# A change to a kernel

A Trainium2 kernel in raw Bass. Each change is traced through the code before it is run; then its result is given, and at the end why.

## The inputs

From the reference program:

~~~python
D_MODEL = 1024
BATCH = 1
SEQ = 512
DEPTH = 1
DEC_BATCH = 8
DEC_SEQ = 1
PAST_LEN = 4096
PAGE_SIZE = 128
MLA_HEADS = 8
MLA_NOPE = 64
MLA_ROPE = 32
MLA_V = 64
KV_RANK = 128
ROPE_THETA = 10000.0
FOX_HEADS = 8
FOX_DIM = 64
D_MIX = MLA_HEADS * MLA_V + FOX_HEADS * FOX_DIM
Q_BLOCK = 128
SPLITS = (MLA_HEADS * MLA_NOPE, MLA_HEADS * MLA_ROPE, KV_RANK, MLA_ROPE,
          FOX_HEADS * FOX_DIM, FOX_HEADS * FOX_DIM, FOX_HEADS * FOX_DIM, FOX_HEADS)
D_IN_PROJ = MLA_HEADS * (MLA_NOPE + MLA_ROPE) + KV_RANK + MLA_ROPE + 3 * FOX_HEADS * FOX_DIM + FOX_HEADS
PEER_HEADS = 8
PEER_KEYS = 128
PEER_EXPERTS = PEER_KEYS * PEER_KEYS
PEER_DKEY = 256
PEER_TOPK = 16
PEER_BLOCK = 128
NORM_EPS = 1e-6
NEG_INF = -1e30
kernel_name = 'hybrid_mla_fox_peer_step'
~~~

The reference program's inputs, by name, type and shape:

~~~text
x_prompt: float32 [1, 512, 1024]
x_sample: float32 [8, 1, 1024]
cache_mla_latent: float32 [1, 320, 128, 128]
cache_mla_kpe: float32 [1, 320, 128, 32]
cache_fox_k: float32 [1, 320, 128, 8, 64]
cache_fox_v: float32 [1, 320, 128, 8, 64]
cache_fox_logf: float32 [1, 320, 128, 8]
page_table: int32 [8, 32]
g_attn: float32 [1, 1024]
w_in: float32 [1, 1024, 2472]
b_forget: float32 [1, 8]
g_q_nope: float32 [1, 64]
g_q_pe: float32 [1, 32]
g_ckv: float32 [1, 128]
g_k_pe: float32 [1, 32]
w_ukv: float32 [1, 128, 1024]
g_k_nope: float32 [1, 64]
g_fox_q: float32 [1, 64]
g_fox_k: float32 [1, 64]
g_out_mla: float32 [1, 512]
g_out_fox: float32 [1, 512]
w_o: float32 [1, 1024, 1024]
g_ffn: float32 [1, 1024]
w_peer_q: float32 [1, 1024, 2048]
peer_sub_keys: float32 [1, 8, 2, 128, 128]
peer_u: float32 [1, 16384, 1024]
peer_v: float32 [1, 16384, 1024]
~~~

## The kernel

This version passes the check below. Parts that the changes do not touch are left out, as marked.

~~~python
from contextlib import ExitStack
import numpy as np
import concourse.bass as bass
from concourse import mybir
ALU = mybir.AluOpType
ACT = mybir.ActivationFunctionType
AX = mybir.AxisListType
F32 = mybir.dt.float32
U32 = mybir.dt.uint32
I32 = mybir.dt.int32
P = 128
D = 1024
DC = D // P
T = 512
NB = T // P
BD = 8
# ... lines 17 to 19 left out
H = 8
# ... lines 21 to 28 left out
WIN = 2472
PHEADS = 8
NHP = 2 * PHEADS
TOPK = 16
SLOTS = PHEADS * TOPK
EPS = 1e-6
S_MLA = float(KM) ** -0.5
S_FOX = float(FD) ** -0.5
NEG = -1e30
RING = 8
# ... lines 39 to 45 stand in the diff
TAIL_QPE, TAIL_CKV, TAIL_KPE, TAIL_F = 0, 256, 384, 416
TAIL = 424
G_QN, G_QPE, G_CKV, G_KPE, G_KN, G_FQ, G_FK, G_BF = 0, 64, 96, 224, 256, 320, 384, 448
GS = 456
C_ID, C_MASK, C_TRI, C_ONES, C_COS, C_SIN, C_DIM, C_IOTA, C_END = 0, 128, 256, 384, 512, 592, 672, 706, 722
E_HM, E_BT, E_B, E_VE, E_PAR, E_MOD, E_END = 0, 256, 384, 392, 1416, 1418, 1420
def build(nc, x_prompt, x_sample, w_in, w_k, w_v, w_kT, w_o, w_q, sub_keys, gains, g_cols, g_ffn, consts, dec_consts,
          pages, page_rows, kt_pool, kpe_pool, vn_pool, logf_pool, peer_u, peer_v,
          y_prompt, y_sample, lat_p, kpe_p, fk_p, fv_p, lf_p, lat_s, kpe_s, fk_s, fv_s, lf_s):
    ctx = ExitStack()
    with ctx:
# ... lines 57 to 67 left out
        def part(kib, n):
            a = int(kib * KB)
            return arena[:, a:a + n]
# ... lines 71 to 91 left out
        qpT = part(128, NHP * P).rearrange("p (g t) -> p g t", g=NHP)
        qrows = part(64, NHP * P)
        skT = part(136, NHP * P).rearrange("p (g k) -> p g k", g=NHP)
        sc = part(160, 3 * NHP * P).rearrange("p (i g k) -> p i g k", i=3, g=NHP)
# ... lines 96 to 116 left out
        qpT8 = part(22.5, 8 * BD).rearrange("p (h b) -> p h b", h=8)
        WO_S = [16, 20, 24, 32, 36, 40, 44, 48]
        wo_s = [part(k, D) for k in WO_S]
        WQ_S = [160, 168, 176, 0, 8, 52, 60, 144]
        wq_s = [part(k, 2048) for k in WQ_S]
        skT_s = part(152, 2048).rearrange("p (g k) -> p g k", g=NHP)
        oX = part(83, 512)
        qrow = oX
        oL = part(85, 128)
# ... lines 126 to 132 stand in the diff
        oY = part(89, 512)
        pself = part(86, P)[0:BD, :]
        LG = part(168, PAST)
        lgf = dsm[:, 320:352]
        lgi = dsm[:, 352:384].bitcast(U32)
        prow = dsm[:, 384:416].bitcast(I32)
        Wd = W32[:, :, :, :].rearrange("p j c m -> p j (c m)")[:, :, 0:1024:33]
        SCB = [6, 7, 6, 7]
        QKB = [7, 0, 1, 2, 3, 4, 5, 6]
# ... lines 142 to 157 left out
        eidf = ckvn
        lf = sb("lf", [P, 5, H])
        fz = sb("fz", [P, 4, H])
# ... lines 161 to 164 left out
        gate = sb("gate", [P, 2, SLOTS])
        acc = sb("acc", [P, SLOTS])
        ckvT = acc
        topv = sb("topv", [P, NHP, TOPK])
        topi = sb("topi", [P, NHP, TOPK], U32)
        topf = sb("topf", [P, NHP, TOPK])
# ... lines 171 to 174 left out
        ps = ctx.enter_context(nc.psum_tensor("ps", [P, 8, 512], F32))
        ident = con[:, C_ID:C_ID + P]
# ... lines 177 to 236 left out
        gexp_in = sem("gexp_in")
        gexp_out = sem("gexp_out")
        top_done = sem("top_done")
        top_half = sem("top_half")
        idx_ps = sem("idx_ps")
# ... lines 242 to 255 left out
        gates_done = sem("gates_done")
# ... lines 257 to 288 left out
        v_in = sem("v_in")
        sx_in = sem("sx_in")
        swo_in = sem("swo_in")
        swq_in = sem("swq_in")
        d_sb = sem("d_sb")
        soft_max = sem("soft_max")
        soft_exp = sem("soft_exp")
        lg_in = sem("lg_in")
        pd_ps = sem("pd_ps")
        pd_done = sem("pd_done")
# ... lines 299 to 304 stand in the diff
            r = n // KU + 1
            return 128 * r if n < NU else 128 * (NU // KU) + 64 * (r - NU // KU)
        def v_row(b, k):
            return 2 * P * b + P + k + (BD * (k >= SU_AT) + BD * (k >= SV_AT) if b == NB - 1 else 0)
        SU_ROW = 2 * P * (NB - 1) + P + SU_AT
        SV_ROW = 2 * P * (NB - 1) + P + SV_AT + BD
        def gcol(i):
            return 32 * (i % 4) + i // 4
        @block.sync
        def _(sp):
# ... lines 315 to 324 left out
            for t, b in enumerate(ORDER):
                n = ROWS[b]
# ... lines 327 to 341 left out
                if b == SBLK:
# ... lines 343 to 377 left out
            def load_unit(n):
# ... lines 379 to 381 left out
                for j in range(4):
                    e = i * 8 + par * 4 + j
                    pg = sp.value_load(ptab[0:1, e:e + 1], min_val=0, max_val=kt_pool.shape[0] - 1)
                    src = kt_pool if n < NU else vn_pool
                    sp.dma_start(kbuf[:, slot, j, :], src[bass.ds(pg, 1), :, :]
# ... lines 387 to 413 left out
            sp.dma_start(skT_s, sub_keys).then_inc(ssk_in, 16)
# ... lines 415 to 419 left out
        def _(pool):
# ... lines 421 to 431 left out
            for b in range(NB):
# ... lines 433 to 447 left out
                for k in range(P):
                    if b == NB - 1 and k == SU_AT:
                        pool.wait_ge(idxT_done, NB + 1)
                        for i in range(BD):
                            pool.wait_ge(v_used, P * b + k - RING + i + 1)
                            gather(peer_u, idxS[:, i:i + 1], SU_ROW + i)
                    if b == NB - 1 and k == SV_AT:
                        for i in range(BD):
                            pool.wait_ge(v_used, P * b + k - RING + i + 1)
# ... lines 457 to 463 stand in the diff
                    else:
                        pool.wait_ge(u_used, P * (b + 1) + k - RING + 1)
                    gather(peer_v, idxT[:, gcol(k):gcol(k) + 1], v_row(b, k))
        @block.scalar
        def _(act):
            steps = [0, 0, 0]
            LN_EXP = "natural_log_exp_and_others"
            act.preload_act_table_set(LN_EXP)
            def step(ins):
                steps[0] += 1
                ins.then_inc(a_step, 1)
                act.wait_ge(a_step, steps[0])
            def rms(n, k):
# ... lines 477 to 479 left out
                nc.scalar.activation(r0v[0:n, 0:k], lnv[0:n, 0:k], ACT.Exp, scale=-0.5).then_inc(rms_out, 1)
            def x_squares(t):
                m = ROWS[ORDER[t]]
# ... lines 483 to 487 left out
            for t in range(2):
                x_squares(t)
                rms(ROWS[ORDER[t]], 1)
            for t, b in enumerate(ORDER):
                n = ROWS[b]
                vb = b if b < NB else 0
                for k, i in enumerate(PROJ_ORDER):
# ... lines 495 to 509 left out
                step(nc.scalar.activation(fz[0:n, 2, :], fz[0:n, 1, :], ACT.Exp, scale=-1.0))
                nc.scalar.activation(fz[0:n, 3, :], fz[0:n, 2, :], ACT.Ln, bias=1.0).then_inc(fexp_done, 1)
# ... lines 512 to 523 left out
                if b == SBLK:
                    continue
                for gi in range(0, 8, 2):
                    act.wait_ge(qk_ps, 8 * b + gi + 1)
                    kd = KM if gi % 4 < 2 else KF
                    src = ps[0:kd, QKB[gi], :].rearrange("p (h t) -> p h t", h=4)
                    h0 = 4 * (gi % 4)
                    dst = QT[0:kd, h0:h0 + 4, :] if gi < 4 else KT[0:kd, h0:h0 + 4, b * P:(b + 1) * P]
                    nc.scalar.activation(dst, src, ACT.Copy).then_inc(qk_even, 1)
# ... lines 533 to 539 left out
                for hh in range(16):
# ... lines 541 to 543 left out
                    nc.scalar.activation(Pm[:, hh % 2, 0:w], ps[:, 2 + hh % 2, 0:w], ACT.Exp,
# ... lines 545 to 554 left out
                act.wait_ge(o_ps, 16 * (b + 1))
                for i in range(2):
                    last = nc.scalar.activation(sq[:, i * 512:(i + 1) * 512], mx[:, i * 512:(i + 1) * 512],
                                                ACT.Square, accum_out=ssa[:, 1 + i:2 + i])
                last.then_inc(sumsq, 1)
                rms(P, 2)
            def rows_to_ps(b):
                act.wait_ge(xn2_done, b + 1)
                for i in range(2):
# ... lines 564 to 572 stand in the diff
            for b in range(NB):
                if b == 0:
                    h_square(0)
                    rms(P, 1)
                if b == 1:
                    for a in range(1, NB):
                        h_square(a)
                    rms(P, NB - 1)
                    gate_exp(0)
# ... lines 582 to 633 left out
            def score_units(units):
                for n in units:
# ... lines 636 to 651 left out
                    if t == 3:
# ... lines 653 to 655 left out
                        nc.scalar.activation(r0d[:, c % 2, :], r0d[:, c % 2, :], ACT.Exp,
# ... lines 657 to 682 left out
            nc.scalar.activation(SA, SA, ACT.Exp, bias=dsm[:, 34:35], scale=-1.0, accum_out=dsm[:, 36:37])
            nc.scalar.activation(dsm[:, 35:36], dsm[:, 32:33], ACT.Exp, bias=dsm[:, 34:35]).then_inc(soft_exp, 1)
# ... lines 685 to 699 left out
                                 accum_out=ssa[0:BD, 2:3]).then_inc(sumsq, 1)
            rms(BD, 2)
            act.wait_ge(s_h, 1)
            nc.scalar.activation(mxs[0:BD, :], hs[0:BD, :], ACT.Square, accum_out=ssa[0:BD, 3:4]).then_inc(sumsq, 1)
            rms(BD, 1)
            act.wait_ge(s_tr, 2)
            nc.scalar.activation(xTs, ps[:, 7, 0:64].rearrange("p (c t) -> p c t", c=DC), ACT.Copy).then_inc(s_xT, 1)
            act.wait_ge(s_q, 1)
            for j in range(4):
# ... lines 709 to 715 stand in the diff
            act.preload_act_table_set("gelu_and_others")
            act.wait_ge(s_u, BD)
            nc.scalar.activation(acc[:, 0:BD], acc[:, 0:BD], ACT.Gelu).then_inc(gelu_done, 1)
            act.wait_ge(ys_done, 1)
            act.dma_start(y_sample, hs[0:BD, :]).then_inc(stored, 16)
            store_y(3)
        @block.vector
        def _(dve):
            count = {"step": 0, "rms": 0, "ssq": 0, "sq": 0}
# ... lines 725 to 729 left out
            def step(ins):
                dve.wait_ge(v_step, after(ins))
            def rms(n, k):
# ... lines 733 to 736 left out
                step(V_.tensor_scalar(tv[0:n, 0:k], tv[0:n, 0:k], -0.5, 1.5, ALU.mult, ALU.add))
                step(V_.tensor_tensor(rv[0:n, 0:k], tv[0:n, 0:k], r0v[0:n, 0:k], ALU.mult))
            def rms_of(n, src, dim, squares=1):
                count["ssq"] += squares
                dve.wait_ge(sumsq, count["ssq"])
                V_.tensor_scalar(ssv[0:n, 0:src.shape[1]], src, 1.0 / dim, EPS, ALU.mult, ALU.add).then_inc(rms_in, 1)
                rms(n, src.shape[1])
            def heads(ap, n, h=H):
                return ap.rearrange("p (h d) -> p h d", h=h)
            def bc(ap, n, h, d):
                return ap.unsqueeze(2).to_broadcast([n, h, d])
            def gb(a, n, h, d):
                return gs[0:n, a:a + d].unsqueeze(1).to_broadcast([n, h, d])
# ... lines 750 to 754 left out
            def x_mean(t):
                m = ROWS[ORDER[t]]
                count["ssq"] += 1
                dve.wait_ge(sumsq, count["ssq"])
                V_.tensor_scalar(ssv[0:m, 0:1], ssa[0:m, 0:1], 1.0 / D, EPS, ALU.mult, ALU.add).then_inc(rms_in, 1)
            def x_scale(t):
                m = ROWS[ORDER[t]]
                rms(m, 1)
                V_.tensor_scalar(hb[0:m, :], hb[0:m, :], rv[0:m, 0:1], None, ALU.mult).then_inc(x_norm, 1)
            def x_gain(t):
                m = ROWS[ORDER[t]]
                dve.wait_ge(x_tr, t + 1)
                for i in range(2):
                    last = V_.tensor_tensor(xnT[:, 4 * i:4 * i + 4, 0:m],
                                            ps[:, 6 + i, 0:4 * m].rearrange("p (c t) -> p c t", c=4),
                                            gT[:, 4 * i:4 * i + 4].unsqueeze(2).to_broadcast([P, 4, m]), ALU.mult)
# ... lines 771 to 776 left out
            for t, b in enumerate(ORDER):
                n = ROWS[b]
# ... lines 779 to 782 left out
                for i in range(3):
                    V_.tensor_reduce(ssv[0:n, 8 * i:8 * i + 8], heads(sq[0:n, 512 * i:512 * i + 512], n),
                                     AX.X, ALU.add)
                V_.tensor_reduce(ssv[0:n, 24:32], heads(sq[0:n, 1536:1792], n), AX.X, ALU.add)
                V_.tensor_reduce(ssv[0:n, 32:33], sq[0:n, 1792:1920], AX.X, ALU.add)
                step(V_.tensor_reduce(ssv[0:n, 33:34], sq[0:n, 1920:1952], AX.X, ALU.add))
                step(V_.tensor_tensor(ssv[0:n, :], ssv[0:n, :], con[0:n, C_DIM:C_DIM + 34], ALU.mult))
                V_.tensor_scalar(ssv[0:n, :], ssv[0:n, :], EPS, None, ALU.add).then_inc(rms_in, 1)
                step(V_.tensor_tensor(fz[0:n, 0, :], ps[0:n, 4, TAIL_F:TAIL], gs[0:n, G_BF:G_BF + H], ALU.add))
                V_.scalar_tensor_tensor(fz[0:n, 1, :], fz[0:n, 0, :], -1.0, fz[0:n, 0, :], ALU.mult,
# ... lines 793 to 805 left out
                V_.tensor_tensor(pe9[0:n, 0:8, :], heads(ps[0:n, 4, 0:256], n), bc(rv[0:n, 24:32], n, H, RP), ALU.mult)
                V_.tensor_scalar(pe9[0:n, 8, :], ps[0:n, 4, TAIL_KPE:TAIL_F], rv[0:n, 33:34], None, ALU.mult)
                V_.tensor_tensor(q3[:, :, 0:NOPE], heads(ps[0:n, 0, :], n), bc(rv[0:n, 0:8], n, H, NOPE), ALU.mult)
                V_.tensor_tensor(q3f[0:n, :, 0:FD], heads(ps[0:n, 1, :], n), bc(rv[0:n, 8:16], n, H, FD), ALU.mult)
                step(V_.tensor_tensor(k3f[0:n, :, 0:FD], heads(ps[0:n, 2, :], n), bc(rv[0:n, 16:24], n, H, FD), ALU.mult))
# ... lines 811 to 815 left out
                cos = con[0:n, C_COS + 16 * b:C_COS + 16 * b + 16].unsqueeze(1).to_broadcast([n, 9, 16])
                sin = con[0:n, C_SIN + 16 * b:C_SIN + 16 * b + 16].unsqueeze(1).to_broadcast([n, 9, 16])
# ... lines 818 to 820 left out
                step(V_.tensor_tensor(rp9[0:n, :, 0:16], rt[0:n, 0], rt[0:n, 1], ALU.subtract))
                V_.tensor_tensor(rt[0:n, 0], x1, sin, ALU.mult)
                step(V_.tensor_tensor(rt[0:n, 1], x2, cos, ALU.mult))
                V_.tensor_tensor(rp9[0:n, :, 16:32], rt[0:n, 0], rt[0:n, 1], ALU.add).then_inc(rp_done, 1)
                dve.wait_ge(fexp_done, t + 1)
                V_.scalar_tensor_tensor(lf[0:n, b, :], fz[0:n, 0, :], 0.0, fz[0:n, 3, :], ALU.min,
                                        ALU.subtract).then_inc(lf_done, 1)
                count["sq"] += 1
                dve.wait_ge(sq_done, count["sq"])
                step(V_.tensor_reduce(ssv[0:n, 0:8], heads(sq[0:n, 0:512], n), AX.X, ALU.add))
                V_.tensor_scalar(ssv[0:n, 0:8], ssv[0:n, 0:8], 1.0 / NOPE, EPS, ALU.mult, ALU.add).then_inc(rms_in, 1)
                rms(n, 8)
                step(V_.tensor_tensor(k3[:, :, 0:NOPE], heads(ps[0:n, 5, :], n), bc(rv[0:n, 0:8], n, H, NOPE), ALU.mult))
                step(V_.tensor_tensor(k3[:, :, 0:NOPE], k3[:, :, 0:NOPE], gb(G_KN, n, H, NOPE), ALU.mult))
                if b == SBLK:
# ... lines 836 to 840 left out
                cc = ps[:, 7, 256:256 + H].unsqueeze(2)
# ... lines 842 to 844 left out
                for gi in range(1, 8, 2):
                    dve.wait_ge(qk_ps, 8 * b + gi + 1)
                    kd = KM if gi % 4 < 2 else KF
                    src = ps[0:kd, QKB[gi], :].rearrange("p (h t) -> p h t", h=4)
                    h0 = 4 * (gi % 4)
                    dst = QT[0:kd, h0:h0 + 4, :] if gi < 4 else KT[0:kd, h0:h0 + 4, b * P:(b + 1) * P]
                    V_.tensor_copy(dst, src).then_inc(qk_odd, 1)
# ... lines 852 to 857 left out
                for hh in range(16):
                    dve.wait_ge(s_ps, 16 * b + hh + 1)
                    step(V_.tensor_tensor(ps[:, 2 + hh % 2, b * P:w], ps[:, 2 + hh % 2, b * P:w],
                                          con[:, C_MASK:C_MASK + P], ALU.add))
                    V_.tensor_reduce(nmx[:, hh:hh + 1], ps[:, 2 + hh % 2, 0:w], AX.X, ALU.max,
# ... lines 863 to 872 left out
                step(V_.reciprocal(rs[:, :], rs[:, :]))
                V_.tensor_tensor(heads(mx[:, 0:512], P), heads(ps[:, 0, :], P), bc(rs[:, 0:8], P, H, VD), ALU.mult)
                V_.tensor_tensor(heads(mx[:, 512:1024], P), heads(ps[:, 1, :], P), bc(rs[:, 8:16], P, H, VD),
# ... lines 876 to 880 left out
                for i in range(2):
                    last = V_.tensor_tensor(mixT[:, b, 4 * i:4 * i + 4, :],
                                            ps[:, 6 + i, :].rearrange("p (c t) -> p c t", c=4),
                                            gT[:, DC + 4 * i:DC + 4 * i + 4].unsqueeze(2).to_broadcast([P, 4, P]),
# ... lines 885 to 887 left out
            def add_x(b):
# ... lines 889 to 893 left out
                for i in range(2):
                    last = V_.tensor_tensor(h_of[b][:, i * 512:(i + 1) * 512], ps[:, OPB[b] + i, :],
                                            h_of[b][:, i * 512:(i + 1) * 512], ALU.add)
# ... lines 897 to 901 left out
            def top16_of_two(two):
                c = [after(V_.max(v[:, 0:8], src)) for v, _, src, _ in two]
                for i, (v, pos, src, rest) in enumerate(two):
                    dve.wait_ge(v_step, c[i])
                    c[i] = after(V_.max_index(pos[:, 0:8], v[:, 0:8], src))
                for i, (v, pos, src, rest) in enumerate(two):
                    dve.wait_ge(v_step, c[i])
                    c[i] = after(V_.match_replace(rest, v[:, 0:8], src, NEG))
                for i, (v, pos, src, rest) in enumerate(two):
                    dve.wait_ge(v_step, c[i])
                    c[i] = after(V_.max(v[:, 8:16], rest))
                for i, (v, pos, src, rest) in enumerate(two):
                    dve.wait_ge(v_step, c[i])
# ... lines 915 to 926 stand in the diff
                b4 = big.rearrange("p (h a c) -> p h a c", h=heads, a=TOPK)
                b3 = big.rearrange("p (x a) -> p x a", a=TOPK)
                v4 = topv[0:n, hp].rearrange("p (h i) k -> p h i k", i=2)
                f4 = topf[0:n, hp].rearrange("p (h i) k -> p h i k", i=2)
                at = topi[0:n, hp].rearrange("p a b -> p (a b)")
                pos, hi = at[:, 0:m], at[:, m:2 * m]
                fpos = mrep[0:n, :].rearrange("p (i x) -> p i x", i=2)[:, :, 0:m]
                best = gate[0:n, b % 2, own]
                iota = con[0:n, C_IOTA:C_IOTA + TOPK].unsqueeze(1).to_broadcast([n, m, TOPK])
                all4 = [n, heads, TOPK, TOPK]
                if b:
                    dve.wait_ge(idx_ps, b)
                V_.tensor_copy(topf[0:n, hp], topi[0:n, hp])
                step(V_.tensor_tensor(b4, v4[:, :, 0, :].unsqueeze(3).to_broadcast(all4),
                                      v4[:, :, 1, :].unsqueeze(2).to_broadcast(all4), ALU.add))
                for h in range(0, heads, 2):
                    top16_of_two([(best[:, TOPK * k:TOPK * (k + 1)], pos[:, TOPK * k:TOPK * (k + 1)],
                                   big[:, 256 * k:256 * (k + 1)], big[:, 256 * k:256 * (k + 1)])
                                  for k in (h, h + 1)])
                if between:
                    between()
                step(V_.tensor_scalar(hi, pos, 4, None, ALU.logical_shift_right))
                V_.tensor_copy(fpos[:, 0, :], hi)
                step(V_.tensor_scalar(pos, pos, 15, None, ALU.bitwise_and))
                step(V_.tensor_copy(fpos[:, 1, :], pos))
                for i, dst in enumerate((eidf[0:n, own], fpos[:, 0, :])):
                    step(V_.tensor_tensor(b3, fpos[:, i, :].unsqueeze(2).to_broadcast([n, m, TOPK]), iota,
                                          ALU.is_equal))
                    step(V_.tensor_tensor(b4, b4, f4[:, :, i, :].unsqueeze(2).to_broadcast(all4), ALU.mult))
                    step(V_.tensor_reduce(dst, b3, AX.X, ALU.add))
# ... lines 957 to 973 stand in the diff
                n = ROWS[b]
                dve.wait_ge(idx_ps, b + 1)
                V_.tensor_copy((idxT if b < NB else idxS)[:, 0:n], ps[:, 7, 0:n]).then_inc(idxT_done, 1)
            def decode_queries_1():
                dve.wait_ge(dec_in, 96)
                m3 = heads(QK[:, 0:H * KM], BD)
                f3 = heads(QK[:, H * KM:H * KM + 512], BD)
                qm, km = heads(QS[:, 0:H * KM], BD), heads(KS[:, 0:H * KM], BD)
                qf, kf = heads(QS[:, H * KM:QW], BD), heads(KS[:, H * KM:QW], BD)
                V_.tensor_tensor(m3, qm, km, ALU.mult)
                step(V_.tensor_tensor(f3, qf[:, :, 0:FD], kf[:, :, 0:FD], ALU.mult))
                V_.tensor_reduce(dsm[0:BD, 8:16], m3, AX.X, ALU.add)
                V_.tensor_reduce(dsm[0:BD, 0:8], f3, AX.X, ALU.add)
                V_.tensor_copy(dsm[0:BD, 16:24], lf[0:BD, SBLK, :])
# ... lines 988 to 995 left out
                for i in range(2):
                    m = dsm[0:BD, 64 + 128 * i:192 + 128 * i].rearrange("p (b r) -> p b r", b=BD)
                    last = V_.tensor_tensor(m, dcon[0:BD, E_BT:E_BT + P].rearrange("p (b r) -> p b r", b=BD),
                                            dsm[0:BD, 16 * i:16 * i + 16].unsqueeze(1).to_broadcast([BD, BD, 16]),
                                            ALU.mult)
                last.then_inc(dq_in, 1)
            def decode_queries_2():
                dve.wait_ge(d_sb, 1)
                for half in range(2):
                    hs_ = slice(64 * half, 64 * half + 64)
                    last = V_.tensor_copy(qbd[hs_, :, 8 * half:8 * half + 8], qTd[hs_, 4:8, :])
                last.then_inc(dq_in, 1)
                for half in range(2):
                    hs_ = slice(64 * half, 64 * half + 64)
                    for p2 in range(2):
                        for c in range(4):
                            m = 16 * p2 + 2 * c + half
                            V_.tensor_copy(qz[hs_, c, p2::2, m:m + 1], qTd[hs_, c, p2::2].unsqueeze(2))
# ... lines 1014 to 1019 left out
                for q in range(4):
                    for half in range(2):
                        for p2 in range(2):
                            m = 16 * p2 + 8 + 2 * q + half
                            a = 256 + 16 * q + 8 * half
                            last = V_.tensor_copy(qz[:, 4, p2::2, m:m + 1],
                                                  ps[:, 6, a + p2:a + 8:2].unsqueeze(2))
                last.then_inc(dq_done, 1)
            def u_dots(b, lo, hi, between):
                for k in range(lo, hi):
# ... lines 1030 to 1038 left out
                    V_.tensor_tensor_reduce(rows, rows, x, 1.0, 0.0, ALU.mult, ALU.add,
                                            acc[:, k:k + 1]).then_inc(u_used, 1)
            def u_phase(b, between, first=0):
                u_dots(b, first, SLOTS, between)
                dve.wait_ge(gates_done, b + 1)
                dve.wait_ge(gelu_done, b + 1)
                V_.tensor_tensor(acc[:, :], acc[:, :], gate[:, b % 2, :], ALU.mult).then_inc(w_done, 1)
# ... lines 1046 to 1049 left out
            def add_y(b):
                dve.wait_ge(v_used, P * (b + 1))
                dve.wait_ge(h_in, 16 * (b + 1))
                for i in range(2):
                    last = V_.tensor_tensor(hb[:, i * 512:(i + 1) * 512], ps[:, i, :],
                                            hb[:, i * 512:(i + 1) * 512], ALU.add)
# ... lines 1056 to 1059 left out
            def combine_chunk(c):
                dve.wait_ge(chunk_r0, c + 1)
                A, B, R2, r0 = CB[:, c % 2, 0, :], CB[:, c % 2, 1, :], CB[:, c % 2, 2, :], r0d[:, c % 2, :]
                step(V_.tensor_scalar(R2, R2, 1.0 / NOPE, EPS, ALU.mult, ALU.add))
                step(V_.tensor_tensor(R2, R2, r0, ALU.mult))
                step(V_.tensor_tensor(R2, R2, r0, ALU.mult))
                step(V_.tensor_scalar(R2, R2, -0.5, 1.5, ALU.mult, ALU.add))
                step(V_.tensor_tensor(R2, R2, r0, ALU.mult))
                step(V_.tensor_tensor(B, B, R2, ALU.mult))
                V_.tensor_tensor(SA[:, c * CW:(c + 1) * CW], A, B, ALU.add).then_inc(chunk_done, 1)
            def decays():
                dve.wait_ge(lg_gathered, 16 * NPG)
                step(V_.tensor_tensor_scan(LG, con[:, C_ONES:C_ONES + 1].to_broadcast([P, PAST]), LG, 0.0,
                                           ALU.mult, ALU.add))
                step(V_.tensor_tensor(dsm[:, 37:38], LG[:, PAST - 1:PAST], dsm[:, 33:34], ALU.add))
            def soften_1():
                dve.wait_ge(chunk_done, NCH)
                step(V_.scalar_tensor_tensor(SA, LG, dsm[:, 37:38], SA, ALU.subtract, ALU.subtract))
                step(V_.tensor_reduce(dsm[:, 38:39], SA, AX.X, ALU.min))
                V_.scalar_tensor_tensor(dsm[:, 34:35], dsm[:, 32:33], -1.0, dsm[:, 38:39], ALU.mult,
                                        ALU.min).then_inc(soft_max, 1)
            def soften_2():
# ... lines 1082 to 1084 left out
                step(V_.tensor_tensor(dsm[:, 39:40], dsm[:, 36:37], dsm[:, 35:36], ALU.add))
                step(V_.reciprocal(dsm[:, 40:41], dsm[:, 39:40]))
# ... lines 1087 to 1093 left out
            for i in range(2):
                dve.wait_ge(sc_done, i + 1)
                top_subkeys(0, scores_of(0), 4 * i, 4 * i + 4)
            top_experts(0, 0, PHEADS // 2, top_half)
            for i in range(2, 4):
                dve.wait_ge(sc_done, i + 1)
                top_subkeys(0, scores_of(0), 4 * i, 4 * i + 4)
            u_dots(0, 0, 8, {})
            top_experts(0, PHEADS // 2, PHEADS // 2, between=lambda: u_dots(0, 8, 16, {}))
# ... lines 1103 to 1111 left out
            top_subkeys(1, scores_of(1), 0, 16)
            top_experts(1)
# ... lines 1114 to 1117 left out
            top_subkeys(2, scores_of(2), 0, 16)
            top_experts(2)
            open_gates(2)
            step(V_.tensor_copy(lgf, prow))
            step(V_.tensor_scalar(lgf, lgf, 16.0, dcon[:, E_MOD:E_MOD + 1], ALU.mult, ALU.add))
# ... lines 1123 to 1127 left out
                        10: [soften_2]})
            top_subkeys(3, scores_of(3), 0, 16)
            top_experts(3)
            open_gates(3)
            u_phase(3, {1: [lambda: add_y(2)], 2: [lambda: copy_idxT(3)], 4: [lambda: finish_gates(3)]})
            dve.wait_ge(k_used, 4 * NPG)
            step(V_.scalar_tensor_tensor(oX, ps[:, 4, :], dsm[:, 41:42], dcon[:, E_VE:E_VE + 512], ALU.mult, ALU.mult))
            step(V_.scalar_tensor_tensor(oY, ps[:, 5, :], dsm[:, 42:43], dcon[:, E_VE + 512:E_VE + 1024],
                                         ALU.mult, ALU.mult))
# ... lines 1137 to 1142 stand in the diff
            rms_of(BD, ssa[0:BD, 1:3], 512)
            V_.tensor_scalar(mxs[0:BD, 0:512], mxs[0:BD, 0:512], rv[0:BD, 0:1], None, ALU.mult)
            V_.tensor_scalar(mxs[0:BD, 512:1024], mxs[0:BD, 512:1024], rv[0:BD, 1:2], None,
                             ALU.mult).then_inc(s_xn, 1)
            dve.wait_ge(s_tr, 1)
            V_.tensor_tensor(xTs, ps[:, 7, 0:64].rearrange("p (c t) -> p c t", c=DC),
                             gT[:, DC:2 * DC].unsqueeze(2).to_broadcast([P, DC, BD]), ALU.mult).then_inc(s_mT, 1)
            dve.wait_ge(s_op, 1)
            dve.wait_ge(sx_in, 16)
            for i in range(2):
                last = V_.tensor_tensor(hs[0:BD, i * 512:(i + 1) * 512], ps[0:BD, 2 + i, :],
                                        hs[0:BD, i * 512:(i + 1) * 512], ALU.add)
            last.then_inc(s_h, 1)
            rms_of(BD, ssa[0:BD, 3:4], D)
# ... lines 1157 to 1164 stand in the diff
            V_.tensor_copy(dsm[:, 56:64], ps[:, 7, 8:16]).then_inc(s_gT, 1)
            for k in range(BD):
                q = SU_ROW + k
                dve.wait_ge(g[q % RING], 16 * (q // RING + 1))
                dve.wait_ge(s_xb, k + 1)
                V_.tensor_tensor_reduce(heads(ring[:, q % RING, :], P, 2), heads(ring[:, q % RING, :], P, 2),
                                        ps[:, 2 + 2 * (k % 2):4 + 2 * (k % 2), :], 1.0, 0.0, ALU.mult, ALU.add,
                                        acc[:, k:k + 1]).then_inc(s_u, 1)
            dve.wait_ge(gelu_done, NB + 1)
# ... lines 1174 to 1179 left out
            for i in range(2):
                last = V_.tensor_tensor(hs[0:BD, i * 512:(i + 1) * 512], ps[0:BD, 2 + i, :],
                                        hs[0:BD, i * 512:(i + 1) * 512], ALU.add)
# ... lines 1183 to 1185 left out
        def _(pe):
            T_ = nc.tensor
            pe.wait_ge(const_in, 16 * 3)
            def transposes(src, banks, n, done):
                for c in range(DC):
                    last = T_.transpose(ps[:, banks[c // 4], (c % 4) * n:(c % 4) * n + n],
                                        src[0:n, c * P:(c + 1) * P], ident[0:n, 0:n])
                last.then_inc(done, 1)
            def turn_x(t):
                pe.wait_ge(x_norm, t + 1)
                transposes(hb, (6, 7), ROWS[ORDER[t]], x_tr)
# ... lines 1197 to 1200 left out
            for t, b in enumerate(ORDER):
                n = ROWS[b]
# ... lines 1203 to 1228 left out
                T_.transpose(ps[:, 7, 0:n], ckvn[0:n, :], ident[0:n, 0:n]).then_inc(ckv_ps, 1)
# ... lines 1230 to 1232 left out
                if b == SBLK:
# ... lines 1234 to 1241 left out
                for gi in range(8):
                    kd, fox = (KM, 0) if gi % 4 < 2 else (KF, 1)
                    src = Qk if gi < 4 else Kk
                    for j in range(4):
                        h = 4 * (gi % 2) + j
                        o = (H * KM if fox else 0) + h * kd
                        last = T_.transpose(ps[0:kd, QKB[gi], j * P:(j + 1) * P], src[:, o:o + kd], ident)
# ... lines 1249 to 1258 left out
                def turn(hh):
# ... lines 1260 to 1262 left out
                    for a in range(b + 1):
                        last = T_.transpose(ps[:, 4 + hh % 2, a * P:(a + 1) * P], Pm[:, hh % 2, a * P:(a + 1) * P],
                                            ident)
# ... lines 1266 to 1296 left out
            def route(b):
# ... lines 1298 to 1307 left out
                def queries(i):
                    for hp in range(4 * i, 4 * i + 4):
                        for c in range(DC):
                            last = T_.matmul(ps[:, 2 + i, P * (hp % 4):P * (hp % 4) + P],
                                             wq[:, c, P * hp:P * hp + P], xT2[b][:, c * P:(c + 1) * P],
# ... lines 1313 to 1319 left out
                def turn_queries(i):
                    pe.wait_ge(qr_done, 4 * (b - 1) + i + 1)
                    for hp in range(4 * i, 4 * i + 4):
                        last = T_.transpose(ps[:, 2 + i, P * (hp % 4):P * (hp % 4) + P], qrows[:, P * hp:P * hp + P],
                                            ident)
                    last.then_inc(qt_ps, 1)
                def subkey_scores(i):
# ... lines 1327 to 1329 left out
                    for hp in range(4 * i, 4 * i + 4):
                        last = T_.matmul(ps[:, SCB[i], P * (hp % 4):P * (hp % 4) + P], qpT[:, hp, :],
                                         skT[:, hp, :], start=True, stop=True)
# ... lines 1333 to 1352 left out
            def turn_idx(b):
                n = ROWS[b]
                pe.wait_ge(top_done, b + 1)
                if b:
                    pe.wait_ge(sc_done, 4 * NB)
                    pe.wait_ge(W_done, b)
                else:
                    pe.wait_ge(h_made, NB)
                T_.transpose(ps[:, 7, 0:n], eidf[0:n, :], ident[0:n, 0:n]).then_inc(idx_ps, 1)
# ... lines 1362 to 1365 left out
            turn_idx(0)
            for b in range(1, NB):
                route(b)
            def turn_w(b):
# ... lines 1370 to 1372 left out
                T_.transpose(ps[:, 7, 0:P], acc[:, :], ident).then_inc(w_ps, 1)
            def v_phase(b, between={}, beside=None):
# ... lines 1375 to 1377 left out
                def half(k, i):
                    q = v_row(b, k)
                    c, j = k // 4, k % 4
                    return T_.matmul(ps[32 * j:32 * j + 32, i, :], W32[:, j, c, :],
                                     ring[:, q % RING, 512 * i:512 * i + 512], start=(c == 0), stop=(c == 31),
                                     tile_position=(0, 32 * j), skip_group_check=True)
# ... lines 1384 to 1399 left out
            def turn_decode_queries():
                pe.wait_ge(dq_in, 1)
                for c in range(8):
                    T_.transpose(ps[:, 6, 8 * c:8 * c + 8], QN[:, P * c:P * (c + 1)], ident[0:BD, 0:BD])
                for h in range(H):
                    for j in range(4):
                        last = T_.matmul(ps[32 * j:32 * j + RP, 6, 64 + 8 * h:72 + 8 * h],
                                         QS[:, KM * h + NOPE:KM * (h + 1)], ident[0:BD, 0:BD],
                                         start=True, stop=True, tile_position=(0, 32 * j), skip_group_check=True)
# ... lines 1409 to 1418 left out
            def norm_sum(m):
# ... lines 1420 to 1422 left out
                for j in range(4):
                    last = T_.matmul(ps[32 * j:32 * j + 32, 4 + s % 2, 2 * P:3 * P],
                                     dcon[:, E_HM + 32 * (4 * par + q):E_HM + 32 * (4 * par + q) + 32],
                                     sqd[:, m % 2, j * P:(j + 1) * P], start=False, stop=(par == 1 and q == 3),
                                     tile_position=(0, 32 * j), skip_group_check=True)
                last.then_inc(sqd_used, 1)
            def score_step(n, i, behind):
# ... lines 1430 to 1444 left out
                elif i == 1:
                    if par == 0 and s >= 2:
                        pe.wait_ge(abr_done, s - 1)
                    for c in range(4):
                        for j in range(4):
                            T_.matmul(ps[32 * j:32 * j + 32, 4 + s % 2, 0:P], qz[:, c, 2 * j + par, :],
                                      kbuf[:, slot, j, c * P:(c + 1) * P], start=(par == 0 and c == 0),
                                      stop=False, tile_position=(0, 32 * j), skip_group_check=True)
                elif i == 2:
                    norm_sum(4 * n)
                    key_norm(2)
                    for j in range(4):
                        T_.matmul(ps[32 * j:32 * j + 32, 4 + s % 2, P:2 * P], qz[:, 4, 2 * j + par, :],
                                  kbuf[:, slot, j, 512:640], start=False, stop=(par == 1),
                                  tile_position=(0, 32 * j), skip_group_check=True)
                else:
                    norm_sum(4 * n + 1)
                    key_norm(3)
                    for j in range(4):
                        last = T_.matmul(ps[32 * j:32 * j + 32, 4 + s % 2, 0:P], qpz[32 * j:32 * j + RP, par, :],
                                         kpb[32 * j:32 * j + RP, slot, :], start=False, stop=(par == 1),
                                         tile_position=(32 * j, 32 * j), skip_group_check=True)
# ... lines 1467 to 1475 left out
            def turn_probabilities(s):
                if s >= 2:
                    pe.wait_ge(pd_done, s - 1)
                T_.transpose(ps[:, 2 + s % 2, 0:P], SA[:, s * P:(s + 1) * P], ident).then_inc(pd_ps, 1)
            def open_values():
                pe.wait_ge(dq_done, 3)
                T_.transpose(ps[0:BD, 2, 256:384], dsm[:, 48:56], ident).then_inc(pd_ps, 1)
# ... lines 1483 to 1485 left out
                for k in range(2):
                    T_.matmul(ps[:, 4 + k, :], pself, sqd[0:BD, 0, :], start=True, stop=False, skip_group_check=True)
                T_.matmul(ps[:, 6, 0:2 * P], pself, sqd[0:BD, 1, 0:R].unsqueeze(1).to_broadcast([BD, 2, R]),
                          start=True, stop=False, skip_group_check=True)
            def value_unit(v):
# ... lines 1491 to 1496 left out
                for j in range(4):
                    T_.matmul(ps[32 * j:32 * j + 32, 4 + par, :], pTd[:, s % 2, 32 * j:32 * j + 32],
                              kbuf[:, slot, j, 0:512], start=False, stop=True,
                              tile_position=(0, 32 * j), skip_group_check=True)
                for j in range(4):
                    last = T_.matmul(ps[32 * j:32 * j + 32, 6, par * P:(par + 1) * P],
                                     pTd[:, s % 2, 32 * j:32 * j + 32], kbuf[:, slot, j, 512:640],
                                     start=False, stop=True, tile_position=(0, 32 * j), skip_group_check=True)
# ... lines 1505 to 1519 left out
            turn_idx(1)
# ... lines 1521 to 1523 left out
            turn_idx(2)
# ... lines 1525 to 1529 left out
            turn_idx(3)
            value_units(V_U3)
            turn_w(3)
            def turn_latents():
                pe.wait_ge(oL_done, 1)
                T_.transpose(ps[:, 7, 0:P], oL, ident).then_inc(oLT_ps, 1)
# ... lines 1536 to 1542 left out
            def turn_s(rows, count):
                pe.wait_ge(s_xn, count)
                for c in range(DC):
                    last = T_.transpose(ps[:, 7, 8 * c:8 * c + 8], rows[:, c * P:(c + 1) * P], ident[0:BD, 0:BD])
# ... lines 1547 to 1556 left out
            def queries_s(lo, hi):
# ... lines 1558 to 1560 left out
                for c in range(lo, hi):
                    for j in range(4):
                        last = T_.matmul(ps[32 * j:32 * j + BD, 6, :], xTs[:, c, :], wq_s[c][:, 512 * j:512 * j + 512],
                                         start=(c == 0), stop=(c == DC - 1), tile_position=(0, 32 * j),
                                         skip_group_check=True)
                if hi == DC:
                    last.then_inc(s_q, 1)
            def turn_queries_s():
                pe.wait_ge(s_qr, 1)
                for m in range(4):
                    last = T_.transpose(ps[:, 7, m * P:(m + 1) * P], qrow[:, m * P:(m + 1) * P], ident)
                last.then_inc(s_qt, 1)
            def scores_s():
# ... lines 1574 to 1586 stand in the diff
                    pe.wait_ge(s_gT, 1)
                if k >= 2:
                    pe.wait_ge(s_u, k - 1)
                for i in range(2):
                    last = T_.matmul(ps[:, 2 + 2 * (k % 2) + i, :], selT[:, k, :], xs2[:, 512 * i:512 * i + 512],
                                     start=True, stop=True)
                last.then_inc(s_xb, 1)
            def values_s():
                pe.wait_ge(W_done, NB + 1)
                w8 = W32[:, 0, 0:2, :].rearrange("p c m -> p (c m)")
                for k in range(BD):
                    q = SV_ROW + k
                    pe.wait_ge(g[q % RING], 16 * (q // RING + 1))
                    for i in range(2):
                        last = T_.matmul(ps[0:BD, 2 + i, :], w8[:, 8 * k:8 * k + 8],
                                         ring[:, q % RING, 512 * i:512 * i + 512], start=(k == 0), stop=(k == BD - 1))
# ... lines 1603 to 1612 stand in the diff
]
_FLAT = [(T, D), (BD, D), (T, R), (T, RP), (T, H * FD), (T, H * FD), (T, H),
         (BD, R), (BD, RP), (BD, H * FD), (BD, H * FD), (BD, H)]
_NAMES = ["y_prompt", "y_sample", "lat_p", "kpe_p", "fk_p", "fv_p", "lf_p", "lat_s", "kpe_s", "fk_s", "fv_s", "lf_s"]
def _constants():
    c = np.zeros((P, C_END), np.float32)
    i, j = np.arange(P)[:, None], np.arange(P)[None, :]
    c[:, C_ID:C_ID + P] = i == j
    c[:, C_MASK:C_MASK + P] = np.where(j <= i, 0.0, NEG)
# ... lines 1622 to 1648 left out
def _layout(x_prompt, x_sample, cache_mla_latent, cache_mla_kpe, cache_fox_k, cache_fox_v, cache_fox_logf,
# ... lines 1650 to 1663 left out
    return {
# ... lines 1665 to 1668 left out
        "sub_keys": peer_sub_keys[0].reshape(NHP, P, P).transpose(2, 0, 1),
# ... lines 1670 to 1692 left out
~~~

## The check

Each version is built for the chip and then run in the instruction-level simulator with its race detector on. The run must end, and the outputs must be finite and agree with the reference within bounds. A version can fail by a data race, a semaphore race, a deadlock, NaN or inf, wrong values, a read of memory that it has not written, or a refusal by the build. The simulator fills memory that was never written with NaN and refuses most reads of bytes that still belong to an earlier tile. The race detector takes semaphore waits and drains, with what follows from them, as order. Queue order serves between TensorE's matmuls and transposes, except in the row-tile case below; on another engine it does not order a compute instruction's write after an earlier compute instruction's read, whatever the distance. It also counts as data races, when nothing orders them, two engines on one PSUM bank and 32-partition quadrant, reads included; two matmuls from different row tiles of one tiling mode into one bank and quadrant; and two Pool instructions in which different Q7 cores both read or both write the same 16 partitions, the cores being counted from each operand's start partition. A wait on an engine's compute instruction covers its earlier compute instructions. Most reads of SBUF or PSUM bytes last written under another tensor's name are refused, padding included.

## Change 1, to the kernel above

~~~diff
--- before.py
+++ after.py
@@ -39,7 +39,7 @@
 KU = 4
 NU = 2 * NPG
 NCH = 8
-SU_AT, SV_AT = 112, 124
+SU_AT, SV_AT = 80, 92
 CW = PAST // NCH
 K_V0, K_U1, K_V1, K_U2 = range(0, 12), range(12, 36), range(36, 52), range(52, 64)
 V_U2, V_V2, V_U3 = range(0, 6), range(6, 16), range(16, NPG)
@@ -126,7 +126,7 @@
         oLT = part(85.5, 128)
         mxs = part(87, D)
         xTs = part(91, 64).rearrange("p (c t) -> p c t", c=DC)
-        qTs = part(91.25, 128).rearrange("p (g t) -> p g t", g=NHP)
+        qTs = part(92, 512).rearrange("p (g t) -> p g t", g=NHP)
         wvs = part(28, 512)
         xs2 = part(16, D)[0:BD, :]
         selT = part(68, D)[0:BD, :].rearrange("p (t m) -> p t m", t=BD)
@@ -299,6 +299,7 @@
         block = ctx.enter_context(nc.Block())
         ROWS = [P] * NB + [BD]
         SBLK = NB
+        HEADS = [PHEADS] * NB + [PHEADS // 4]
         PROJ_ORDER = [3, 2, 4, 0, 1]
         ORDER = [SBLK] + list(range(NB))
         def k_landed(n):
@@ -457,7 +458,7 @@
                             gather(peer_v, idxS[:, i:i + 1], SV_ROW + i)
                     if b == NB - 1 and SU_AT <= k < SU_AT + BD:
                         pool.wait_ge(s_u, k - SU_AT + 1)
-                    elif b == NB - 1 and k >= SV_AT:
+                    elif b == NB - 1 and SV_AT <= k < SV_AT + BD:
                         pool.wait_ge(sv_used, k - SV_AT + 1)
                     elif k >= RING:
                         pool.wait_ge(v_used, P * b + k - RING + 1)
@@ -564,9 +565,9 @@
                     last = nc.scalar.activation(ps[:, i, :], xn2[:, b, i * 512:(i + 1) * 512], ACT.Copy)
                 last.then_inc(xps_done, 1)
             def gate_exp(b):
-                n = ROWS[b]
+                own = gate[:, b % 2, 0:TOPK * HEADS[b]]
                 act.wait_ge(gexp_in, b + 1)
-                nc.scalar.activation(gate[0:n, b % 2, :], gate[0:n, b % 2, :], ACT.Exp).then_inc(gexp_out, 1)
+                nc.scalar.activation(own, own, ACT.Exp).then_inc(gexp_out, 1)
             def h_square(b):
                 act.wait_ge(h_made, b + 1)
                 nc.scalar.activation(xn2[:, b, :], h_of[b], ACT.Square, accum_out=ssh[:, b:b + 1]).then_inc(sumsq, 1)
@@ -709,7 +710,7 @@
                 last = nc.scalar.activation(qrow[32 * j:32 * j + BD, :], ps[32 * j:32 * j + BD, 6, :], ACT.Copy)
             last.then_inc(s_qr, 1)
             act.wait_ge(s_qt, 1)
-            nc.scalar.activation(qTs.rearrange("p (j m) t -> p m j t", j=4),
+            nc.scalar.activation(qTs[:, :, 0:BD].rearrange("p (j m) t -> p m j t", j=4),
                                  ps[:, 7, :].rearrange("p (m j t) -> p m j t", m=4, j=4)[:, :, :, 0:BD],
                                  ACT.Copy).then_inc(s_qT, 1)
             gate_exp(4)
@@ -915,12 +916,12 @@
                     c[i] = after(V_.max_index(pos[:, 8:16], v[:, 8:16], rest))
                 dve.wait_ge(v_step, c[1])
             def top_subkeys(b, scores, lo, hi):
-                n = ROWS[b]
+                n = P
                 for hp in range(lo, hi, 2):
                     top16_of_two([(topv[0:n, hp + i, :], topi[0:n, hp + i, :], scores(hp + i),
                                    mrep[0:n, i * P:(i + 1) * P]) for i in range(2)])
             def top_experts(b, lo=0, heads=PHEADS, done=top_done, between=None):
-                n = ROWS[b]
+                n = P
                 hp, m = slice(2 * lo, 2 * (lo + heads)), TOPK * heads
                 own = slice(TOPK * lo, TOPK * lo + m)
                 big = sc[0:n, b % 3, hp, :].rearrange("p g k -> p (g k)")
@@ -957,17 +958,17 @@
                 step(V_.scalar_tensor_tensor(eidf[0:n, own], eidf[0:n, own], float(P), fpos[:, 0, :], ALU.mult, ALU.add))
                 V_.tensor_copy(eidx[0:n, own], eidf[0:n, own]).then_inc(done, 1)
             def open_gates(b):
-                n = ROWS[b]
-                g3 = gate[0:n, b % 2, :].rearrange("p (h k) -> p h k", h=PHEADS)
-                step(V_.tensor_copy(fz[0:n, 0, :].unsqueeze(2), g3[:, :, 0:1]))
-                V_.tensor_tensor(g3, g3, bc(fz[0:n, 0, :], n, PHEADS, TOPK), ALU.subtract).then_inc(gexp_in, 1)
+                m = HEADS[b]
+                g3 = gate[:, b % 2, 0:TOPK * m].rearrange("p (h k) -> p h k", h=m)
+                step(V_.tensor_copy(fz[:, 0, 0:m].unsqueeze(2), g3[:, :, 0:1]))
+                V_.tensor_tensor(g3, g3, bc(fz[:, 0, 0:m], P, m, TOPK), ALU.subtract).then_inc(gexp_in, 1)
             def finish_gates(b):
-                n = ROWS[b]
-                g3 = gate[0:n, b % 2, :].rearrange("p (h k) -> p h k", h=PHEADS)
+                m = HEADS[b]
+                g3 = gate[:, b % 2, 0:TOPK * m].rearrange("p (h k) -> p h k", h=m)
                 dve.wait_ge(gexp_out, b + 1)
-                step(V_.tensor_reduce(fz[0:n, 1, :], g3, AX.X, ALU.add))
-                step(V_.reciprocal(fz[0:n, 2, :], fz[0:n, 1, :]))
-                V_.tensor_tensor(g3, g3, bc(fz[0:n, 2, :], n, PHEADS, TOPK), ALU.mult).then_inc(gates_done, 1)
+                step(V_.tensor_reduce(fz[:, 1, 0:m], g3, AX.X, ALU.add))
+                step(V_.reciprocal(fz[:, 2, 0:m], fz[:, 1, 0:m]))
+                V_.tensor_tensor(g3, g3, bc(fz[:, 2, 0:m], P, m, TOPK), ALU.mult).then_inc(gates_done, 1)
             def scores_of(b):
                 return lambda hp: sc[:, b % 3, hp, :]
             def copy_idxT(b):
@@ -1137,6 +1138,7 @@
             V_.tensor_tensor(oX, oX, oY, ALU.add)
             step(V_.tensor_scalar(oL, ps[:, 6, 0:P], dsm[:, 41:42], None, ALU.mult))
             V_.scalar_tensor_tensor(oL, ps[:, 6, P:2 * P], dsm[:, 42:43], oL, ALU.mult, ALU.add).then_inc(oL_done, 1)
+            V_.memset(qTs.rearrange("p g t -> p (g t)"), 0.0)
             dve.wait_ge(d_ps, 3)
             V_.tensor_copy(mxs[0:BD, 0:512], ps[0:BD, 3, :])
             V_.tensor_copy(mxs[0:BD, 512:1024], ps[0:BD, 2, :]).then_inc(dm_done, 1)
@@ -1157,8 +1159,8 @@
             V_.scalar_tensor_tensor(xs2, hs[0:BD, :], rv[0:BD, 0:1], gf[0:BD, :], ALU.mult, ALU.mult).then_inc(s_xn, 1)
             V_.tensor_copy(selT, ident[0:BD, 0:BD].unsqueeze(2).to_broadcast([BD, BD, P])).then_inc(selT_done, 1)
             dve.wait_ge(s_sc, 1)
-            top_subkeys(SBLK, lambda hp: ps[0:BD, 2 + hp // 4, P * (hp % 4):P * (hp % 4) + P], 0, 16)
-            top_experts(SBLK)
+            top_subkeys(SBLK, lambda i: ps[:, 2, P * i:P * i + P], 0, 2 * HEADS[SBLK])
+            top_experts(SBLK, 0, HEADS[SBLK])
             open_gates(SBLK)
             finish_gates(SBLK)
             copy_idxT(SBLK)
@@ -1574,13 +1576,18 @@
                 pe.wait_ge(s_qT, 1)
                 pe.wait_ge(ssk_in, 16)
                 for hp in range(NHP):
-                    last = T_.matmul(ps[0:BD, 2 + hp // 4, P * (hp % 4):P * (hp % 4) + P], qTs[:, hp, :],
-                                     skT_s[:, hp, :], start=True, stop=True)
+                    j, i = hp // 2 % 4, 2 * (hp // 8) + hp % 2
+                    last = T_.matmul(ps[32 * j:32 * j + 32, 2, P * i:P * i + P], qTs[:, hp, :], skT_s[:, hp, :],
+                                     start=True, stop=True, tile_position=(0, 32 * j), skip_group_check=True)
                 last.then_inc(s_sc, 1)
             def turn_experts_s():
                 pe.wait_ge(gates_done, NB + 1)
-                T_.transpose(ps[:, 7, 8:16], gate[0:BD, 0, :], ident[0:BD, 0:BD])
-                turn_idx(SBLK)
+                for j in range(4):
+                    of = slice(32 * j, 32 * j + 32)
+                    for i, src in enumerate((eidf[of, 0:32], gate[of, 0, 0:32])):
+                        last = T_.matmul(ps[of, 7, BD * i:BD * i + BD], src, ident[of, 32 * j:32 * j + BD],
+                                         start=True, stop=True, tile_position=(32 * j, 32 * j), skip_group_check=True)
+                last.then_inc(idx_ps, 1)
             def spread_s(k):
                 if k == 0:
                     pe.wait_ge(selT_done, 1)
@@ -1603,10 +1610,10 @@
                     last.then_inc(sv_used, 1)
             v_phase(3, {4: turn_latents, 8: heads_by_token, 16: lambda: turn_s(mxs[0:BD, :], 1), 22: lambda: project_s(0), 26: lambda: project_s(1),
                         32: lambda: turn_s(xs2, 2), 40: lambda: queries_s(0, 4), 42: lambda: queries_s(4, 8),
-                        48: turn_queries_s, 54: scores_s, 102: turn_experts_s, 103: lambda: spread_s(0),
-                        104: lambda: spread_s(1), 109: lambda: spread_s(2), 110: lambda: spread_s(3),
-                        111: lambda: spread_s(4), 112: lambda: spread_s(5), 113: lambda: spread_s(6),
-                        114: lambda: spread_s(7), SV_AT: values_s})
+                        48: turn_queries_s, 54: scores_s, 68: turn_experts_s, 71: lambda: spread_s(0),
+                        72: lambda: spread_s(1), 77: lambda: spread_s(2), 78: lambda: spread_s(3),
+                        79: lambda: spread_s(4), 80: lambda: spread_s(5), 81: lambda: spread_s(6),
+                        82: lambda: spread_s(7), SV_AT: values_s})
 _OUTS = [
     ((1, T, D)), ((BD, 1, D)), ((1, 1, T, R)), ((1, 1, T, RP)), ((1, 1, T, H, FD)), ((1, 1, T, H, FD)), ((1, 1, T, H)),
     ((1, BD, 1, R)), ((1, BD, 1, RP)), ((1, BD, 1, H, FD)), ((1, BD, 1, H, FD)), ((1, BD, 1, H)),
~~~

### Trace

1. Hunks in order.
 - `SU_AT, SV_AT`: 112, 124 become 80, 92. This moves ring rows in `v_row`, `SU_ROW`, `SV_ROW` and the Pool branches.
 - `qTs`: 128 words at 91.25 KiB become 512 words at 92 KiB, shape [P,16,32].
 - `HEADS`: new list, [8,8,8,8,2].
 - Pool branch: `sv_used` only for `SV_AT <= k < SV_AT + BD`.
 - `gate_exp`: all partitions, `TOPK * HEADS[b]` columns.
 - ACT copy: writes `qTs[:, :, 0:BD]`.
 - `top_subkeys`, `top_experts`: n = P.
 - `open_gates`, `finish_gates`: m heads, P partitions.
 - DVE: new memset of `qTs`.
 - SBLK calls: scores from bank 2, 4 lists, 2 heads.
 - `scores_s`: output in four column tiles of bank 2.
 - `turn_experts_s`: eight 32x32 matmuls into bank 7, increment of `idx_ps`.
 - `v_phase(3)`: new positions.

2. Ring rows in block 3, with base = 2*128*3+128 = 896. `v_row(3,79)` = 975. `SU_ROW` = 976, so sample u rows are 976..983. `v_row(3,80)` = 984 and `v_row(3,91)` = 995. `SV_ROW` = 896+92+8 = 996, rows 996..1003. `v_row(3,92)` = 1004 and `v_row(3,127)` = 1039. No gap and no duplicate, so `16 * (q // RING + 1)` keeps matching one gather per slot per turn.

3. Does each gather wait for the use of its slot's previous row?
 - SU i: row 976+i replaces 968+i, which is k=72+i; the wait is `v_used` >= 384+80-8+i+1 = 457+i, the row of k=72+i.
 - k=80..87: row 984+(k-80) replaces SU row k-80; wait `s_u` >= k-79.
 - k=88..91: row k+904 replaces that of k-8; the wait on `v_used` fits.
 - SV i: row 996+i replaces 988+i, which is k=84+i; wait 384+85+i.
 - k=92..99 replace SV rows; wait `sv_used` >= k-91.
 - k=100: row 1012 replaces 1004, which is k=92; wait `v_used` >= 477. The narrowed branch is what makes k=100..127 correct: `sv_used` only reaches 8, so the old form would have asked for 9 at k=100. Closed.

4. Can the new positions deadlock? Pool stops at k=80 for `idxT_done` >= 5. PE has `turn_experts_s` at 68, needing `gates_done` 5. That needs `s_sc` (trip 54), DVE and ACT `gate_exp(4)`, none of which needs a row past 79. `spread_s(0)` and `(1)` at 71, 72 need `selT_done` and `s_gT`. `spread_s(2)` at 77 needs `s_u` >= 1: SU row 0 needs only k=72 used. `spread_s(3)` at 78 needs row 1, so k=73. At 79, row 2 needs k=74. Trip 80 needs the gather of k=80, issued after SU row 7 (k=79 used) and `s_u` >= 1. At 82, `spread_s(7)` needs `s_u` >= 6; its SU rows are all out, and `spread_s(5)` came at 80. Gather k=87 needs `s_u` >= 8, supplied after trip 82. `values_s` at 92 needs `W_done` 5 and SV rows; SV row 7 needs k=91 used. The body of `v_phase` is left out; the shift of 32 is a multiple of the four column tiles and of RING, so phase with both is retained. No cycle.

5. `qTs` space: 512 words are 2 KiB, 92..94 KiB. Printed neighbours `mxs` (87..91) and `xTs` (91..91.25) do not overlap. `oY` is 89..91. Other arena views are left out, so an unseen tenant of 92..94 cannot be tested. The memset follows `dve.wait_ge(k_used, 4 * NPG)`, the point after which the other views of this region are reused.

6. Who writes the 24 padding columns, and is the memset ordered against ACT's write? The memset precedes `...then_inc(s_xn, 1)` on DVE, and a wait on a compute instruction covers the engine's earlier compute instructions. PE waits on `s_xn` in `turn_s`, later raises `s_q` and `s_qt`, and ACT waits for those before the copy. So the write of columns 0:8 is ordered after the zeros, and PE reads zeros in 8:32. The copy's destination has strides 32, 128, 1 for m, j, t: three free dims, matching `hp = 4*j + m`.

7. `scores_s`: lhsT [128,32], rhs [128,128], out 32 partitions of bank 2. For hp=0: j=0, i=0. hp=7: j=3, i=1. hp=8: j=0, i=2. hp=15: j=3, i=3. Each (j,i) is met once. Head h lies in quadrant h%4, local head h//4, with both key halves adjacent. All are row tile 0, so no row-tile collision. Every product has start and stop; the Trainium skill's PSUM page says `first_mm` clears bits, not data, so four regions in one bank survive. Quadrants 1..3 of bank 2 are newly touched here; the printed earlier use there is `turn_probabilities`, whose copies (`pd_done`) precede the value products' reads of `pTd`. The waits in `value_unit` are left out, but its matmul needs that data and the code passes. PE's waits on `s_xn` in `turn_s` also cover DVE's earlier reads.

8. DVE for SBLK: lists 0..3, `range(0, 4, 2)`. m=32; `big` is [P,512]; `b4` 2x16x16 = 512; `b3` 32x16; `at` is 64 wide, so `pos` 0:32 and `hi` 32:64. `fpos` is 2 x 128 cut to 32. The loop over heads takes k=0,1. Shapes fit. `big` is `sc[:, 1]` at 168 KiB, where `wq_s[1]` lay; PE read that before `s_sc`, on which DVE waits. `eidf` rewriting waits `idx_ps` >= 4. Full-partition writes of `eidx` have the same order as the former 8 rows, since its block-3 gathers were consumed through DVE's own waits.

9. Can padding rows put NaN into the 32-row contraction? Their scores are 0, so maxima are 0 or at worst NEG. Sums reach -2e30, finite. Gates are exp of a non-positive value with the first term exp(0)=1, so the reciprocal is finite. Ties or even unusual indices give a finite `eidf`, and the identity multiplies it by 0. Rows 8..31 of every quadrant are written with n = P and m = 32 before the read. Closed.

10. `turn_experts_s`: out[s,t] = sum over p of `eidf[32j+p, s]` * `ident[32j+p, 32j+t]` = `eidf[32j+t, s]`. Operands start at 32j, output at 32j, tile (32j,32j): legal by the tensor engine page of the Trainium skill. Each row tile has its own quadrant, so no two share a bank and quadrant. The dropped waits of `turn_idx`: `top_done` is covered by the later DVE `gates_done`; `W_done` 4 and `sc_done` are met before this phase. Bank 7's previous content was read by ACT before `s_qT`, which PE awaited. The last matmul's increment covers the other seven, and makes `idx_ps` exactly 5.

11. `copy_idxT(SBLK)` reads columns 0:8 and the gates read 8:16; both outputs have the same slot permutation, and sums over 128 slots do not depend on it. `gate_exp(4)` uses slot 0, columns 0:32, matching `gate[of, 0, 0:32]`. `fz[:, 0, 0:m]` is written before each use, with steps between. The softmax remains per head of 16. For blocks 0..3, widths are unchanged.

12. Weighing: ring arithmetic, waits, tiles and padding all close. The riskiest new access is the contraction over 32 rows of `eidf` and `gate`, closed by the `V_.memset(qTs...)` and n = P. The residual doubt is the unseen arena use of 92..94 KiB and the unseen body of `v_phase`. The forecast is a pass.

Verdict before the run: it passes the check (chance of passing: 84 in 100).

### Result

The version passed the check. It also gave the right result on a Trainium2 chip.

## Why change 1 passed

A near version deadlocked:

~~~text
DeadlockException: Deadlock detected!
simulate(): machine quiescent with 40 timeline(s) still parked — deadlock:
  Core 0: PL is stuck at I-13274 (RegisterMove, just before kernel.py:423): sv_used (Sem227) is 8 and must be >= 9. Everything found on this core that adds to it has run; PE I-25955 (Matmult, kernel.py:1608) is the last in program order.
  Core 0: DVE is stuck at I-18573 (EventSemaphore, just before kernel.p
~~~

From that version to this one:

~~~diff
--- before.py
+++ after.py
@@ -459,5 +459,5 @@
                     if b == NB - 1 and SU_AT <= k < SU_AT + BD:
                         pool.wait_ge(s_u, k - SU_AT + 1)
-                    elif b == NB - 1 and k >= SV_AT:
+                    elif b == NB - 1 and SV_AT <= k < SV_AT + BD:
                         pool.wait_ge(sv_used, k - SV_AT + 1)
                     elif k >= RING:
~~~

The place most easily broken is the Pool wait before each `peer_v` gather after the sample rows. `values_s` takes eight rows, so `sv_used` ends at 8. With `SV_AT` at 124, the old test `k >= SV_AT` covered only k = 124 to 127 and asked for at most 4. With `SV_AT` at 92 it would cover k = 92 to 127 and ask for 9 at k = 100.

The near version shows exactly this: "sv_used (Sem227) is 8 and must be >= 9", with every increment found on that core already run. Pool parks there. Its unissued gathers likely account for the other parked timelines, since the message is cut off at DVE.

`elif b == NB - 1 and SV_AT <= k < SV_AT + BD:` limits the wait to k = 92 to 99, values 1 to 8. At k = 100 the code falls to `pool.wait_ge(v_used, P * b + k - RING + 1)`, which is 477. Row 1012 replaces row 1004, the row of k = 92, whose use is the 477th, so this is also the right slot guard. The rule comes from the code and the message: a wait may not exceed the total of the increments that can reach it.

The trace in hindsight. The forecast was right. Step 3 decided it: it worked out that the old branch "would have asked for 9 at k=100" and that the new one waits for 477, and the near version's message confirms the first number. Step 12 named another place as the riskiest, the padded contraction.

Step 7 is false in "the printed earlier use there is `turn_probabilities`": `queries` and `turn_queries` with i = 0 also write all partitions of bank 2, and the `hh` loops work in `ps[:, 2 + hh % 2, ...]`.

Step 4 is false in taking "the shift of 32" for every position: `turn_experts_s` moves from 102 to 68, a shift of 34, which is a multiple neither of four nor of RING.

Step 5 (tenants of 92 to 94 KiB), part of step 7 (`value_unit` waits), step 8 (readers of `eidx`) and step 4 (body of `v_phase`) rested on left-out lines. The pass settles these doubts for the simulator, and the chip run gave the right result.

To carry over. When a special-row position in a ring moves earlier, recompute each wait up to the loop's last trip and compare it with the semaphore's final count. An open-ended branch that was safe for four trips can outrun eight increments.
